# A change to a kernel

A Trainium2 kernel in raw Bass. Each change is traced through the code before it is run; then its result is given, and at the end why.

## The inputs

From the reference program:

~~~python
D_MODEL = 1024
BATCH = 1
SEQ = 512
DEPTH = 1
HEAD_DIM = 64
N_ATTN_HEADS = 8
ATTN_WIDTH = N_ATTN_HEADS * HEAD_DIM
N_CONV_GROUPS = 8
CONV_WIDTH = D_MODEL - ATTN_WIDTH
CONV_K = 3
IN_WIDTH = 3 * ATTN_WIDTH + 3 * CONV_WIDTH
DILATED_BRANCHES = ((128, 1), (512, 4), (2048, 16))
MAX_HALF = max(w // 2 for w, _ in DILATED_BRANCHES)
Q_BLOCK = 128
N_EXPERTS = 32
TOP_K = 4
D_FF = D_MODEL
SWIGLU_ALPHA = 1.702
SWIGLU_LIMIT = 7.0
EXPERT_BLOCK = 256
RMS_EPS = 1e-5
NEG_INF = -1e30
kernel_name = "hybrid_dilated_attn_shortconv_moe_encoder"
_drawn_inputs = setup_inputs
def setup_inputs(seed: int = 0) -> dict:
    key = jax.random.key(seed)
    ks = jax.random.split(key, 16)
    f32 = jnp.float32
    def gain(k, n):
        return jnp.ones((DEPTH, n), f32) + 0.02 * jax.random.normal(k, (DEPTH, n), f32)
    return {
        "x": jax.random.normal(ks[0], (BATCH, SEQ, D_MODEL), f32),
        "mix_norm_g": gain(ks[1], D_MODEL),
        "w_in": jax.random.normal(ks[2], (DEPTH, D_MODEL, IN_WIDTH), f32) * D_MODEL ** -0.5,
        "conv_w": jax.random.normal(ks[3], (DEPTH, CONV_K, CONV_WIDTH), f32) * CONV_K ** -0.5,
        "attn_out_norm_g": gain(ks[4], ATTN_WIDTH),
        "conv_out_norm_g": gain(ks[5], CONV_WIDTH),
        "w_out": jax.random.normal(ks[6], (DEPTH, D_MODEL, D_MODEL), f32) * D_MODEL ** -0.5,
        "ffn_norm_g": gain(ks[7], D_MODEL),
        "w_router": jax.random.normal(ks[8], (DEPTH, D_MODEL, N_EXPERTS), f32) * D_MODEL ** -0.5,
        "b_router": 0.01 * jax.random.normal(ks[9], (DEPTH, N_EXPERTS), f32),
        "w_gate_up": jax.random.normal(ks[10], (DEPTH, N_EXPERTS, D_MODEL, 2 * D_FF), f32) * D_MODEL ** -0.5,
        "b_gate_up": 0.01 * jax.random.normal(ks[11], (DEPTH, N_EXPERTS, 2 * D_FF), f32),
        "w_down": jax.random.normal(ks[12], (DEPTH, N_EXPERTS, D_FF, D_MODEL), f32) * D_FF ** -0.5,
        "b_down": 0.01 * jax.random.normal(ks[13], (DEPTH, N_EXPERTS, D_MODEL), f32),
        "final_norm_g": jnp.ones((D_MODEL,), f32) + 0.02 * jax.random.normal(ks[14], (D_MODEL,), f32),
    }
def setup_inputs(seed=0):
    import zlib
    import numpy as np
    out = dict(_drawn_inputs(seed))
    spreads = {}
    factors = {'b_gate_up': 8.0, 'b_down': 8.0, 'final_norm_g': 2.873}
    for name, (base, spread) in spreads.items():
        noise = np.random.default_rng([zlib.crc32(name.encode()), seed]).standard_normal(out[name].shape)
        drawn = base * np.exp(spread * noise) if base else spread * noise
        out[name] = __import__('jax').numpy.asarray(drawn.astype(out[name].dtype))
    for name, factor in factors.items():
        out[name] = (out[name] * factor).astype(out[name].dtype)
    return out
~~~

## The kernel

This version passes the check below. Parts that the changes do not touch are left out, as marked.

~~~python
from contextlib import ExitStack
import math
import concourse.bass as bass
from concourse import mybir
P = 128
F32 = mybir.dt.float32
F32R = mybir.dt.float32r
I32 = mybir.dt.int32
U32 = mybir.dt.uint32
ALU = mybir.AluOpType
ACT = mybir.ActivationFunctionType
AX = mybir.AxisListType
SEQ, D_MODEL = 512, 1024
TT = SEQ // P
KD = D_MODEL // P
# ... lines 16 to 24 left out
CHUNK = 2048
RAW_FRONT, SPLIT_FRONT = 4, 2
# ... lines 27 to 57 left out
def build(nc, x, mix_norm_g, w_in, conv_w, attn_out_norm_g, conv_out_norm_g, w_out, ffn_norm_g,
# ... lines 59 to 68 left out
    def sb(name, shape, dt=F32):
        return ctx.enter_context(nc.sbuf_tensor(name, shape, dt))
    def sem(name):
        return ctx.enter_context(nc.semaphore(name))
    def overlay(offset, *tensors):
        with ExitStack() as c:
            if offset:
                c.enter_context(nc.sbuf_tensor(f"before_{tensors[0][0]}", [P, offset // 4], F32))
            got = [c.enter_context(nc.sbuf_tensor(n, s, d)) for n, s, d in tensors]
        return got if len(got) > 1 else got[0]
    with ctx:
        raw01 = sb("raw01", [P, RAW_FRONT, CHUNK])
        with ExitStack() as front_only:
            hi01 = front_only.enter_context(nc.sbuf_tensor("hi01", [P, SPLIT_FRONT, CHUNK], F32R))
            lo01 = front_only.enter_context(nc.sbuf_tensor("lo01", [P, SPLIT_FRONT, CHUNK], F32R))
        with ExitStack() as lists_only:
# ... lines 85 to 87 left out
            first_xT = lists_only.enter_context(nc.sbuf_tensor("first_xT", [P, KD, TILE], F32))
# ... lines 89 to 91 left out
        g_mix = sb("g_mix", [P, KD])
        g_merge = sb("g_merge", [P, KD])
        sq_t = sb("sq_t", [P, 2, SEQ])
        g_ffn, g_ffn_8 = sb("g_ffn", [P, KD]), sb("g_ffn_8", [P, KD])
# ... lines 96 to 102 left out
        ss_s = sb("ss_s", [P, TT, KD])
# ... lines 104 to 113 left out
        w_r = sb("w_r", [P, KD, E])
        b_r = sb("b_r", [P, E])
        K, W = 1024, 896
        merged = overlay(0, ("merged", [P, KD, SEQ], F32))
        sq_x, sq_odd = overlay(0, ("sq_x", [P, D_MODEL], F32), ("sq_odd", [P, D_MODEL], F32))
        xnT_hi, xnT_lo = overlay(16 * K, ("xnT_hi", [P, KD, SEQ], F32R), ("xnT_lo", [P, KD, SEQ], F32R))
# ... lines 120 to 133 left out
        mT_hi, mT_lo = overlay(16 * K, ("mT_hi", [P, KD, SEQ], F32R), ("mT_lo", [P, KD, SEQ], F32R))
        x1 = overlay(48 * K, ("x1", [P, TT, D_MODEL], F32))
        x1T = overlay(64 * K, ("x1T", [P, KD, SEQ], F32))
# ... lines 137 to 155 left out
        xT, aT, x_got = overlay(16 * K, ("xT", [P, KD, TILE], F32), ("aT", [P, KD, TILE], F32),
# ... lines 157 to 163 left out
                                     ("b_gu", [P, 2, QUARTER], F32), ("raw_a", [P, 2, CHUNK], F32),
                                     ("raw_e", [P, 1, CHUNK], F32))
        g_fin_row = overlay(92 * K, ("g_fin_row", [P, D_MODEL], F32))
        with ExitStack() as expert_banks:
            gu_bank = expert_banks.enter_context(nc.psum_tensor("gu_bank", [P, GROUPS, 512], F32))
            first_gu_bank = expert_banks.enter_context(nc.psum_tensor("first_gu_bank", [P, GROUPS, 512], F32))
        with ExitStack() as final_banks:
            fin_bank = final_banks.enter_context(nc.psum_tensor("fin_bank", [P, 8, 512], F32))
        bank = [ctx.enter_context(nc.psum_tensor(f"bank{i}", [P, 512], F32)) for i in range(8)]
        x_loaded = [sem(f"x_loaded{u}") for u in range(TT // 2)]
        ss_odd_ready = sem("ss_odd_ready")
        x_again = sem("x_again")
        params_loaded = sem("params_loaded")
        g_mix_loaded = sem("g_mix_loaded")
        front_loaded = [sem(f"front_loaded{i}") for i in range(RAW_FRONT)]
        consts_made = sem("consts_made")
        bits_ready, bias_ready = sem("bits_ready"), sem("bias_ready")
        ident_cleared, ident_made = sem("ident_cleared"), sem("ident_made")
        log_m_made, first_bias_ready = sem("log_m_made"), sem("first_bias_ready")
        pool_step, dve_step, act_step = sem("pool_step"), sem("dve_step"), sem("act_step")
        ss_x_ready, var_x_ready, std_x_ready = sem("ss_x_ready"), sem("var_x_ready"), sem("std_x_ready")
        rstd_x_ready, x_scaled, ones_made = sem("rstd_x_ready"), sem("x_scaled"), sem("ones_made")
        xT_turned, xnT_hi_ready, xnT_lo_ready = sem("xT_turned"), sem("xnT_hi_ready"), sem("xnT_lo_ready")
        front_hi, front_lo, mix_half_used = sem("front_hi"), sem("front_lo"), sem("mix_half_used")
        first_loaded = [sem("first_loaded0"), sem("first_loaded1")]
        first_hi, first_lo = sem("first_hi"), sem("first_lo")
        sq_attn_added, sq_conv_added = sem("sq_attn_added"), sem("sq_conv_added")
        proj_ready, proj_hi_ready, proj_taken = sem("proj_ready"), sem("proj_hi_ready"), sem("proj_taken")
        scores_ready, scores_taken = sem("scores_ready"), sem("scores_taken")
        max_ready, exp_ready, probs_ready = sem("max_ready"), sem("exp_ready"), sem("probs_ready")
        probs_turned, pT_act_ready, pT_dve_ready = sem("probs_turned"), sem("pT_act_ready"), sem("pT_dve_ready")
        pair_ready, pair_taken = sem("pair_ready"), sem("pair_taken")
        sq_attn_ready, sq_attn_summed = sem("sq_attn_ready"), sem("sq_attn_summed")
        conv_ready = sem("conv_ready")
        sq_conv_ready, sq_conv_summed = sem("sq_conv_ready"), sem("sq_conv_summed")
        var_g_ready, std_g_ready = sem("var_g_ready"), sem("std_g_ready")
        mT_hi_ready, mT_lo_ready = sem("mT_hi_ready"), sem("mT_lo_ready")
        mix_ready, mix_taken = sem("mix_ready"), sem("mix_taken")
        x1_turned, x1T_act_ready, x1T_dve_ready = sem("x1_turned"), sem("x1T_act_ready"), sem("x1T_dve_ready")
        router_ready = sem("router_ready")
        ss_1_ready, var_1_ready, std_1_ready, rstd_1_ready = (
            sem("ss_1_ready"), sem("var_1_ready"), sem("std_1_ready"), sem("rstd_1_ready"))
        xn_scaled, xn_stored = sem("xn_scaled"), sem("xn_stored")
        w_r_ready, x1_stored = sem("w_r_ready"), [sem(f"x1_stored{t}") for t in range(TT)]
        gate_shift_ready, gate_exp_ready = sem("gate_shift_ready"), sem("gate_exp_ready")
        mask_summed = sem("mask_summed")
        mask_ready, rank_ready, counts_ready = sem("mask_ready"), sem("rank_ready"), sem("counts_ready")
        iota_n_made, pick_ready = sem("iota_n_made"), sem("pick_ready")
        first_xT_act_ready, first_xT_dve_ready = sem("first_xT_act_ready"), sem("first_xT_dve_ready")
        slots_made, lists_summed, lists_taken = sem("slots_made"), sem("lists_summed"), sem("lists_taken")
        entry_made, entry_ready = sem("entry_made"), sem("entry_ready")
        extra_ready = sem("extra_ready")
        lists_emptied, lists_ready, lists_held = sem("lists_emptied"), sem("lists_ready"), sem("lists_held")
        b_gu_loaded, b_dn_loaded = sem("b_gu_loaded"), sem("b_dn_loaded")
        b_gu_spread, b_dn_spread = sem("b_gu_spread"), sem("b_dn_spread")
        w_loaded = [sem(f"w_loaded{i}") for i in range(RAW)]
        w_used = sem("w_used")
        gather_list_loaded, x_gathered = sem("gather_list_loaded"), sem("x_gathered")
        x_got_cleared = sem("x_got_cleared")
        y_shared_added = sem("y_shared_added")
        got_turned, x_turned, x_gained = sem("got_turned"), sem("x_turned"), sem("x_gained")
        rows_q_made = sem("rows_q_made")
        gu_taken, gate_clamped, lin_clamped = sem("gu_taken"), sem("gate_clamped"), sem("lin_clamped")
        sig_ready, lin_gated, act_ready = sem("sig_ready"), sem("lin_gated"), sem("act_ready")
        aT_ready, b_row_cleared = sem("aT_ready"), sem("b_row_cleared")
        y_taken, y_ready, y_half_taken = sem("y_taken"), sem("y_ready"), sem("y_half_taken")
        y_most_taken = sem("y_most_taken")
        scatter_list_loaded, y_stored = sem("scatter_list_loaded"), sem("y_stored")
        g_fin_loaded = sem("g_fin_loaded")
        token_row_made, last_list_taken = sem("token_row_made"), sem("last_list_taken")
        last_token_made, last_pick_made, fin_ready = sem("last_token_made"), sem("last_pick_made"), sem("fin_ready")
        fin_half_ready = sem("fin_half_ready")
        sum_ready = sem("sum_ready")
        sum_loaded = [sem(f"sum_loaded{t}") for t in range(TT)]
        ss_f_ready, var_f_ready, std_f_ready = sem("ss_f_ready"), sem("var_f_ready"), sem("std_f_ready")
        rstd_f_ready, out_ready, out_stored = sem("rstd_f_ready"), sem("out_ready"), sem("out_stored")
        def raw_slot(m):
            return raw_slots(m, 1)
        def raw_slots(m, n):
            for ring in (raw01, raw_a, raw_b, raw_d, raw_e, raw_c):
                if m < ring.shape[1]:
                    return ring[:, m:m + n, :].rearrange("p two n -> p (two n)")
                m -= ring.shape[1]
        TWO_AT = (0, 2, 4, 6, 10)
        def starts_two(m):
            return m >= RAW and m % RAW in TWO_AT
        def ends_two(m):
            return m >= RAW and m % RAW - 1 in TWO_AT
        ONCE = 6
        def place(m):
            if ONCE <= m < ONCE + 2:
                return raw_once[:, m - ONCE, :]
            return raw_slot(m % RAW)
        def gu_chunk(n, i):
            return i if n == 0 else n * JOB - DN_CHUNKS + i
        def dn_chunk(n, i):
            return n * JOB + 2 * GU_CHUNKS + i
        def last_dn_chunk(i):
            return FIRST * JOB - DN_CHUNKS + i
        def later(first, b, step):
            return first if isinstance(b, int) and b == 0 else b * step + first
        assert BODY * JOB == TURNS * RAW
        def expert(j):
            return j % E if isinstance(j, int) else j & (E - 1)
        def round_(j):
            return j // E if isinstance(j, int) else j >> (E.bit_length() - 1)
        def fixed(eng, value):
            return value if isinstance(value, int) else eng.snap(eng.to_reg(value))
        def job_no(eng, n, b):
            return fixed(eng, later(n, b, BODY))
        def turns_of(eng, b):
            return [fixed(eng, later(16 * (turn + 1), b, 16 * TURNS)) for turn in range(TURNS + 2)]
        def is_split(i):
            return next(c[0] for n, c in enumerate(chunks) if i < first_tile[n + 1]) == "qk"
        def conv_tile(c):
            return [t for i in range(N_IN) if chunks[i][0] == "conv" for t in range(first_tile[i], first_tile[i + 1])][c]
        def m_hi(k):
            return first_hi_m[:, k, :] if k < 2 else mT_hi[:, k, :]
        def m_lo(k):
            return first_lo_m[:, k, :] if k < 2 else mT_lo[:, k, :]
        def splits_to(i):
            return sum(is_split(n) for n in range(i + 1))
        def front_loads(s):
            return 32 * (s // RAW_FRONT + (s % RAW_FRONT != 0))
        def first_half(ring, n):
            return ring[:, 0, :].rearrange("p (k two n) -> p k two n", k=KD, two=2)[:, :, n, :]
        def bodies(eng):
            eng.wait_ge(extra_ready, 1)
            extra = eng.value_load(extra_sb[0:1, 0:1], min_val=0, max_val=ROUNDS - 1)
            jobs = extra * E + (E - FIRST + BODY - 1)
            return eng.snap(jobs if BODY == 1 else (jobs * 171) >> 9)
        def wait_used(eng, s):
            if s < N_IN:
                eng.wait_ge(proj_ready, first_tile[s + 1])
            elif (s - N_IN) % 2 == 0:
                eng.wait_ge(mix_half_used, (s - N_IN) // 2 + 1)
            else:
                eng.wait_ge(mix_ready, 2 * TT * ((s - N_IN) // 2 + 1))
        def by_half(rows):
            return rows.rearrange("p two n -> p (two n)").rearrange("p (h two n) -> p h two n", h=2, two=2)
        def by_token(columns):
            return columns.rearrange("q (t p) -> q p t", t=TT)
        def in_fours(columns):
            return columns.rearrange("q (p t) -> q p t", t=TT)
        def turn_bank(t, g):
            return bank[2 * t + g] if t < TT - 1 else bank[g]
        PAIRS, ADDED = TT // 2, TT - 1
        LOGIT_BANK, RANK_BANK, COUNT_BANK, LIST_BANK, PICK_BANK = (2, 4), 3, 1, 0, 6
        block = ctx.enter_context(nc.Block())
        @block.sync
        def _(sp):
            for u in range(PAIRS):
                sp.dma_start(x_sb[:, 2 * u:2 * u + 2, :],
                             x[0].rearrange("(p t) n -> p t n", t=TT)[:, 2 * u:2 * u + 2, :]).then_inc(x_loaded[u], 16)
            w_in_v = w_in[0].rearrange("(k p) n -> p k n", p=P)
            for s in range(N_FRONT):
                if s >= RAW_FRONT:
                    sp.wait_ge(front_hi, s - RAW_FRONT + 1)
                    sp.wait_ge(front_lo, s - RAW_FRONT + 1)
                slot = raw01[:, s % RAW_FRONT, :]
                for n in range(2):
                    if s < N_IN:
                        c = chunks[s][1 + n]
                        src = w_in_v[:, :, c * P:(c + 1) * P]
                        dst = slot.rearrange("p (k two n) -> p k two n", k=KD, two=2)[:, :, n, :]
                    else:
                        c = 2 * (s - N_IN) + n
# ... lines 331 to 348 left out
            def wait_slot(m, b, turns):
# ... lines 350 to 357 left out
                elif m == RAW_FRONT:
# ... lines 359 to 362 left out
                elif m == ONCE + 2:
                    sp.wait_ge(lists_emptied, 16)
                elif m == ONCE:
                    sp.wait_ge(mT_lo_ready, KD)
                elif m == RAW_FRONT + 6:
                    sp.wait_ge(router_ready, PAIRS)
            def load_early(m):
                if m < GU_CHUNKS:
                    load_first_gu(m)
                else:
                    load_gu(expert(1), m - gu_chunk(1, 0), m, 0, [])
            def job(n, b=0, first=0):
                j, turns = job_no(sp, n, b), turns_of(sp, b)
                e, before_e = fixed(sp, expert(j)), fixed(sp, expert(j - 1))
                for i in range(first, GU_CHUNKS):
                    load_gu(e, i, gu_chunk(n, i), b, turns)
                for i in range(0, DN_CHUNKS, 2):
                    load_dn(before_e, i, dn_chunk(n - 1, i), b, turns, 2)
            def store_x1(t):
                sp.wait_ge(mix_taken, TT * 2 + 2 * t + 2)
                sp.dma_start(sum_rows[t * P:(t + 1) * P, :], x1[:, t, :]).then_inc(x1_stored[t], 16)
            def store_xn(t):
                sp.wait_ge(xn_scaled, t + 1)
                sp.dma_start(xn_rows[t * P:(t + 1) * P, :], xn[:, t, :]).then_inc(xn_stored, 16)
            for m in (0, 1, 4, 5, 8, 9, 6, 7, 2, 3):
                load_early(m)
            for t in range(TT - 1):
                store_x1(t)
            store_xn(0)
            store_xn(1)
            store_x1(TT - 1)
            load_early(10)
            load_early(11)
            store_xn(2)
            store_xn(3)
            job(1, 0, RAW - gu_chunk(1, 0))
            count = bodies(sp)
            with sp.Fori(0, count) as b:
                for n in range(FIRST, FIRST + BODY):
                    job(n, b)
            turns = turns_of(sp, count)
            last_e = fixed(sp, expert(later(FIRST - 1, count, BODY)))
            for i in range(DN_CHUNKS):
                load_dn(last_e, i, last_dn_chunk(i), count, turns)
            sp.wait_ge(extra_ready, 1)
            sp.wait_ge(lists_ready, 16 * TT * TOPK)
            sp.dma_start(g_fin_row[:, :], final_norm_g.partition_broadcast(P)).then_inc(g_fin_loaded, 16)
            stored = fixed(sp, later((FIRST - 1) * 16, count, BODY * 16))
            used = fixed(sp, later(gu_chunk(FIRST - 1, GU_CHUNKS - 1) + 1, count, BODY * JOB))
            sp.wait_ge(y_stored, stored)
            sp.wait_ge(w_used, used)
            for t in range(TT):
                sp.dma_start(raw01[:, t, 0:D_MODEL], sum_rows[t * P:(t + 1) * P, :]).then_inc(sum_loaded[t], 16)
            for t in range(ADDED):
                sp.wait_ge(out_ready, t + 1)
                sp.dma_start(out[0, t * P:(t + 1) * P, :], raw01[:, t, 0:D_MODEL]).then_inc(out_stored, 16)
            for n in range(2):
                cols = slice(n * 512, (n + 1) * 512)
                sp.wait_ge(out_ready, ADDED + n + 1)
                sp.dma_start(out[0, ADDED * P:TT * P, cols], raw01[:, ADDED, cols]).then_inc(out_stored, 16)
            sp.wait_ge(out_stored, 16 * (TT + 1))
        @block.gpsimd
        def _(pool):
            steps = 0
            def made(ins):
                nonlocal steps
                steps += 1
                ins.then_inc(pool_step, 1)
                pool.wait_ge(pool_step, steps)
            pool.memset(ones[:, :], 1.0).then_inc(ones_made, 1)
            pool.memset(ident[:, :], 0.0).then_inc(ident_cleared, 1)
            made(pool.iota(diff[:, 0:1], pattern=[[0, 1]], base=0, channel_multiplier=1))
            def bias(h):
                slope = 2.0 ** (-8.0 * (h + 1) / HEADS)
                pool.wait_ge(scores_taken, h // 2 * 2 * TT)
                made(pool.tensor_scalar(bias_h[:, h % 2, :], absd[:, :], -slope * HEAD_DIM ** 0.5, None, ALU.mult))
                pool.tensor_tensor(bias_h[:, h % 2, :], bias_h[:, h % 2, :], log_m[:, :], ALU.add)\
                    .then_inc(bias_ready, 1)
            per_p = [(g_merge[:, 0:NA], attn_out_norm_g[0].rearrange("(k p) -> p k", p=P)),
                     (g_merge[:, NA:KD], conv_out_norm_g[0].rearrange("(k p) -> p k", p=P)),
                     (g_ffn[:, :], ffn_norm_g[0].rearrange("(k p) -> p k", p=P)),
                     (g_ffn_8[:, :], ffn_norm_g[0].rearrange("(p k) -> p k", p=P)),
                     (conv_c[:, 0, :], conv_w[0, 0].rearrange("(k p) -> p k", p=P)),
                     (conv_c[:, 1, :], conv_w[0, 1].rearrange("(k p) -> p k", p=P)),
                     (conv_c[:, 2, :], conv_w[0, 2].rearrange("(k p) -> p k", p=P)),
                     (b_r[:, :], b_router[0].partition_broadcast(P)),
                     (w_r[:, :, :], w_router[0].rearrange("(k p) e -> p k e", p=P))]
            for dst, src in per_p:
                pool.dma_start(dst, src, allow_slow_non_contiguous=True).then_inc(params_loaded, 16)
            pool.wait_ge(xnT_lo_ready, KD)
            pool.iota(diff[:, :], pattern=[[-1, W]], base=(TT - 1) * P, channel_multiplier=1).then_inc(consts_made, 1)
            pool.memset(z_sb[:, :], 0.0).then_inc(consts_made, 1)
            def convolve(c):
                dst = merged[:, NA + c, :]
                pool.wait_ge(proj_taken, conv_tile(CONV_DONE[c]) + 1)
                made(pool.tensor_tensor(z_sb[:, 1:SEQ + 1], gc_sb[:, :], u_sb[:, c % 2, :], ALU.mult))
                made(pool.tensor_scalar(dst, z_sb[:, 0:SEQ], conv_c[:, 0, c:c + 1], None, ALU.mult))
                for i in (1, 2):
                    made(pool.tensor_scalar(tap[:, :], z_sb[:, i:SEQ + i], conv_c[:, i, c:c + 1], None, ALU.mult))
                    made(pool.tensor_tensor(dst, dst, tap[:, :], ALU.add))
                pool.tensor_tensor(dst, dst, gb_sb[:, :], ALU.mult).then_inc(conv_ready, 1)
                pool.wait_ge(conv_ready, c + 1)
            pool.wait_ge(params_loaded, 16 * 9)
            pool.wait_ge(bits_ready, 3)
            pool.wait_ge(log_m_made, 1)
            for h in range(2, HEADS):
                bias(h)
                if h == 5:
                    convolve(0)
            for c in range(1, NC_ - 1):
                convolve(c)
            pool.wait_ge(scores_ready, HEADS * TT)
            for t in range(TT):
                pool.dma_start(x1[:, t, :], x[0, t * P:(t + 1) * P, :]).then_inc(x_again, 16)
            pool.wait_ge(pair_ready, NA)
            pool.memset(b_row[:, :, :], 0.0).then_inc(b_row_cleared, 1)
            made(pool.memset(empty[:, :], NONE))
            pool.dma_start(lists.rearrange("(p r) c -> p (r c)", p=P), empty[:, :]).then_inc(lists_emptied, 16)
            pool.iota(iota_e[:, :], pattern=[[1, E]], base=0, channel_multiplier=0,
                      allow_small_or_imprecise_dtypes=True).then_inc(consts_made, 1)
            pool.iota(token[:, :], pattern=[[P, TT]], base=-NONE, channel_multiplier=1,
                      allow_small_or_imprecise_dtypes=True).then_inc(consts_made, 1)
            made(pool.memset(before[:, :], 1.0))
            pool.affine_select(out=before[:, :], in_=before[:, :], compare_op=ALU.is_gt, fill=0.0, base=0,
                               pattern=[[1, P]], channel_multiplier=-1).then_inc(consts_made, 1)
            made(pool.memset(entry[:, :, :], 0))
            pool.iota(entry[:, :, 0].bitcast(I32), pattern=[[P, TT], [0, TOPK]], base=0, channel_multiplier=1)\
                .then_inc(entry_made, 1)
            wait_used(pool, N_FRONT - 1)
            pool.iota(iota_n[:, :], pattern=[[1, ENGINES], [ENGINES, RUN]], base=0, channel_multiplier=0,
                      allow_small_or_imprecise_dtypes=True).then_inc(iota_n_made, 1)
            pool.memset(x_got[:, :, :], 0.0).then_inc(x_got_cleared, 1)
            last_token = pool.to_reg(SEQ - 1)
            last_quarter = pool.to_reg(COLS * SEQ - 1)
            xn_quarters = xn_rows.rearrange("s (c n) -> (s c) n", c=COLS)
            def list_at(j):
                return fixed(pool, j * 2)
            def take_list(dst, words, at, done):
                pool.tensor_copy(dst[0:TILE, 0:words], lists_sb[0:TILE, bass.ds(at, words)]).then_inc(done, 1)
            def gather(j):
                at, taken = fixed(pool, j), fixed(pool, j)
                if not (isinstance(j, int) and j == 1):
                    turned = fixed(pool, j - 1)
                    pool.wait_ge(x_gathered, j * 16 * GROUPS - 16 * GROUPS)
                pool.tensor_copy(gather_list[:, 0:GROUPS].unsqueeze(2), rows_q[:, :, bass.ds(at, 1)])\
                    .then_inc(gather_list_loaded, 1)
                pool.wait_ge(xn_stored, 16 * TT)
                pool.wait_ge(gather_list_loaded, taken)
                if not (isinstance(j, int) and j == 1):
                    pool.wait_ge(x_turned, turned)
                gather_rows()
            def gather_rows():
                for r in range(GROUPS):
                    pool.indirect_dma_start(out=x_got[:, r, :], out_offset=None, in_=xn_quarters,
                                            in_offset=bass.IndirectOffsetOnAxis(ap=gather_list[:, r:r + 1], axis=0),
                                            bounds_check=last_quarter, oob_is_err=False).then_inc(x_gathered, 16)
            def scatter(j, after):
                pool.wait_ge(y_ready, fixed(pool, j + 1))
                then = after()
                for t in range(TT):
                    pool.wait_ge(x1_stored[t], 16)
                pool.indirect_dma_start(out=sum_rows, in_=y_out[0:TILE, :], in_offset=None,
                                        out_offset=bass.IndirectOffsetOnAxis(ap=scatter_list[0:TILE, 0:1], axis=0),
                                        bounds_check=last_token, oob_is_err=False,
                                        compute_op=ALU.add).then_inc(y_stored, 16)
                return then
            def spread_dn():
                pool.partition_broadcast(b_dn[:, 0:D_FF], b_dn[0:1, 0:D_FF]).then_inc(b_dn_spread, 1)
            def take_scatter_list(j, at):
                if not (isinstance(j, int) and j == 0):
# ... lines 533 to 592 left out
        def _(act):
# ... lines 594 to 597 left out
            for u in range(PAIRS):
                both = slice(2 * u, 2 * u + 2)
                act.wait_ge(x_loaded[u], 16)
# ... lines 601 to 606 left out
            def split_front(s):
# ... lines 608 to 610 left out
                act.activation(hi01[:, s % SPLIT_FRONT, :], raw01[:, s % RAW_FRONT, :], ACT.Copy)\
                   .then_inc(front_hi, 1)
            def split_first(n):
                act.wait_ge(first_loaded[n], 16)
                act.activation(first_half(hi01, n), first_half(raw01, n), ACT.Copy)\
                   .then_inc(first_hi if n == 0 else front_hi, 1)
            split_first(0)
            act.wait_ge(g_mix_loaded, 16)
            for k in range(KD):
                act.wait_ge(xT_turned, k + 1)
                act.activation(in_fours(xnT_hi[:, k, :]), by_token(bank[k][:, :]), ACT.Copy, scale=g_mix[:, k:k + 1])\
                   .then_inc(xnT_hi_ready, 1)
            split_first(1)
            split_front(1)
            def take(s, n):
# ... lines 626 to 628 left out
                act.wait_ge(proj_ready, i + 1)
# ... lines 630 to 705 left out
            for k in range(NA, KD):
# ... lines 707 to 796 left out
        def _(dve):
# ... lines 798 to 849 left out
            def square_odd(u):
                t = 2 * u + 1
                dve.wait_ge(x_loaded[u], 16)
# ... lines 853 to 880 left out
            def split_front(s):
# ... lines 882 to 885 left out
                dve.tensor_tensor(lo01[:, s % SPLIT_FRONT, :], raw01[:, s % RAW_FRONT, :],
                                  hi01[:, s % SPLIT_FRONT, :], ALU.subtract).then_inc(front_lo, 1)
            def split_first(n):
                dve.wait_ge(first_loaded[n], 16)
                dve.wait_ge(first_hi if n == 0 else front_hi, 1)
                dve.tensor_tensor(first_half(lo01, n), first_half(raw01, n), first_half(hi01, n), ALU.subtract)\
                   .then_inc(first_lo if n == 0 else front_lo, 1)
            split_first(0)
            dve.wait_ge(g_mix_loaded, 16)
            for k in range(KD):
                dve.wait_ge(xnT_hi_ready, k + 1)
                dve.scalar_tensor_tensor(in_fours(xnT_lo[:, k, :]), by_token(bank[k][:, :]), g_mix[:, k:k + 1],
                                         in_fours(xnT_hi[:, k, :]), ALU.mult, ALU.subtract).then_inc(xnT_lo_ready, 1)
            split_first(1)
            split_front(1)
            def take(s, n):
                i, kind = first_tile[s] + n, chunks[s][0]
                if kind == "conv":
# ... lines 904 to 908 left out
                    dve.wait_ge(proj_ready, i + 1)
                    dve.tensor_copy(dst, bank[i % 2][:, :]).then_inc(proj_taken, 1)
                    return
                if kind == "v":
                    dve.wait_ge(proj_ready, i + 1)
# ... lines 914 to 1026 left out
            for k in range(NA, KD):
# ... lines 1028 to 1039 left out
            for k in range(KD):
# ... lines 1041 to 1049 left out
            def take_x1T(t):
                dve.wait_ge(x1_turned, 2 * t + 2)
                dve.tensor_copy(x1T[:, TT:KD, t * P:(t + 1) * P],
# ... lines 1053 to 1138 left out
            dve.tensor_tensor(first_xT[:, TT:KD, :],
                              bank[PICK_BANK + 1][:, 0:TT * TILE].rearrange("p (k n) -> p k n", k=TT),
                              g_ffn[:, TT:KD].unsqueeze(2).to_broadcast([P, TT, TILE]), ALU.mult)\
# ... lines 1142 to 1212 left out
            def turn_got(j, gathered):
                dve.wait_ge(x_gathered, gathered)
                dve.transpose(xT[:, :, :].rearrange("p k (r t) -> p k r t", r=GROUPS),
                              x_got[:, :, :].rearrange("p r (f k) -> p k r f", k=KD)).then_inc(x_turned, 1)
            def gain_got(j):
                dve.wait_ge(x_turned, j)
                dve.tensor_tensor(xT[:, :, :], xT[:, :, :], g_ffn_8[:, :].unsqueeze(2).to_broadcast([P, KD, TILE]),
# ... lines 1220 to 1229 left out
            def turn_act(j, used):
                dve.wait_ge(act_ready, j + 1)
                for i in range(DN_CHUNKS):
                    if not (isinstance(j, int) and j == 0):
                        dve.wait_ge(w_used, used[i])
                    dve.transpose(aT[:, 2 * i:2 * i + 2, :].rearrange("p k (r t) -> p k r t", r=GROUPS),
                                  lin_in[:, :, :].rearrange("p r (f k) -> p k r f", k=KD)[:, 2 * i:2 * i + 2])\
# ... lines 1237 to 1284 left out
            clamp(0, GU_CHUNKS)
            gate(0)
            turn_act(0, 0)
            def job(n, b=0, last=False):
                j = job_no(dve, n, b)
                gu_loads = fixed(dve, j * 16 + 16)
                dve.wait_ge(b_gu_loaded, gu_loads)
                done = [fixed(dve, later(dn_chunk(n - 1, i) + 1, b, BODY * JOB)) for i in range(DN_CHUNKS)]
                spread_gu()
                gathered, turned = fixed(dve, j * 16 * GROUPS + 16 * GROUPS), fixed(dve, j + 1)
                clamp(j, later(gu_chunk(n, GU_CHUNKS - 1) + 1, b, BODY * JOB))
                turn_got(j + 1, gathered)
                gain_got(turned)
                gate(j)
                turn_act(j, done)
                if last:
                    take_y(j - 1, done[-1])
                else:
                    take_y_wide(j - 1, done[-1])
            job(1)
            count = bodies(dve)
            whole = dve.snap(count - 1)
            with dve.Fori(0, whole) as b:
                job(FIRST, b)
            job(FIRST, whole, last=True)
            end = fixed(dve, later(FIRST, count, BODY))
            dve.wait_ge(last_list_taken, 1)
            dve.tensor_copy(last_token[0:TILE, :], last_list[0:TILE, 0:1]).then_inc(last_token_made, 1)
            dve.wait_ge(last_token_made, 1)
            dve.wait_ge(token_row_made, 1)
            dve.tensor_scalar(last_pick[0:TILE, :], token_row[0:TILE, :], last_token[0:TILE, 0:1],
                              last_list[0:TILE, 1:2].bitcast(F32), ALU.is_equal, ALU.mult).then_inc(last_pick_made, 1)
            take_y(end - 1, later(FIRST * JOB, count, BODY * JOB), 6)
            dve.wait_ge(g_fin_loaded, 16)
            def add_last(t):
                dve.wait_ge(sum_loaded[t], 16)
                dve.wait_ge(fin_ready, t + 1)
                row = raw01[:, t, 0:D_MODEL].rearrange("p (two n) -> p two n", two=2)
                dve.tensor_tensor(row, row, fin_bank[:, 2 * t:2 * t + 2, :], ALU.add).then_inc(sum_ready, 1)
            dve.wait_ge(sum_loaded[0], 16)
            dve.wait_ge(fin_half_ready, 1)
            dve.tensor_tensor(raw01[:, 0, 0:512], raw01[:, 0, 0:512], fin_bank[:, 0, :], ALU.add)
            dve.wait_ge(fin_ready, 1)
            dve.tensor_tensor(raw01[:, 0, 512:1024], raw01[:, 0, 512:1024], fin_bank[:, 1, :], ALU.add)\
               .then_inc(sum_ready, 1)
            for t in range(TT):
                if t + 1 < ADDED:
                    add_last(t + 1)
                dve.wait_ge(ss_f_ready, t + 1)
                dve.tensor_scalar(std_f[:, t:t + 1], ss_f[:, t:t + 1], 1.0 / D_MODEL, EPS, ALU.mult, ALU.add)\
                   .then_inc(var_f_ready, 1)
                dve.wait_ge(std_f_ready, t + 1)
                dve.reciprocal(rstd_f[:, t:t + 1], std_f[:, t:t + 1]).then_inc(rstd_f_ready, 1)
                dve.wait_ge(rstd_f_ready, t + 1)
                row = raw01[:, t, 0:D_MODEL]
                total = row if t < ADDED else fin_bank[:, 2 * t:2 * t + 2, :].rearrange("p two n -> p (two n)")
                if t < ADDED:
                    dve.scalar_tensor_tensor(row, total, rstd_f[:, t:t + 1], g_fin_row[:, :], ALU.mult, ALU.mult)\
                       .then_inc(out_ready, 1)
                else:
                    for n in range(2):
                        cols = slice(n * 512, (n + 1) * 512)
                        dve.scalar_tensor_tensor(row[:, cols], total[:, cols], rstd_f[:, t:t + 1], g_fin_row[:, cols],
                                                 ALU.mult, ALU.mult).then_inc(out_ready, 1)
        @block.tensor
        def _(pe):
            def product(dst, a_hi, a_lo, b_hi, b_lo, start, stop):
                pe.matmul(dst, a_hi, b_hi, start=start, stop=False)
                pe.matmul(dst, a_hi, b_lo, start=False, stop=False)
                return pe.matmul(dst, a_lo, b_hi, start=False, stop=stop)
            def keep_clock(n, b=5):
                for _ in range(n):
                    pe.matmul(bank[b][:, 0:P], ones[:, :], ones[:, :], start=True, stop=True)
            pe.wait_ge(ones_made, 1)
            keep_clock(18)
            for t in range(TT):
                if t == 0:
                    pe.wait_ge(ident_made, P // GROUP)
                pe.wait_ge(x_scaled, t + 1)
                for k in range(KD):
                    ins = pe.transpose(bank[k][:, t * P:(t + 1) * P], x_sb[:, t, k * P:(k + 1) * P], ident[:, :])
                    if t == TT - 1:
                        ins.then_inc(xT_turned, 1)
            def project(s, n, first=0, last=KD):
                i = first_tile[s] + n
                if i == 0:
                    pe.wait_ge(first_lo, 1)
                elif n == 0 or i == 1:
                    pe.wait_ge(front_lo, s + 1)
                if i >= 2:
                    pe.wait_ge(proj_taken, i - 1)
                hi = hi01[:, s % 2, :].rearrange("p (k n) -> p k n", k=KD)
                lo = lo01[:, s % 2, :].rearrange("p (k n) -> p k n", k=KD)
                for k in range(first, last):
                    if i == 0:
                        pe.wait_ge(xnT_lo_ready, k + 1)
                    if chunks[s][0] == "v":
                        cols = slice(n * P, (n + 1) * P)
                        ins = product(bank[i % 2][:, 0:2 * P], xnT_hi[:, k, cols], xnT_lo[:, k, cols],
                                      hi[:, k, :], lo[:, k, :], k == 0, k == KD - 1)
                    else:
                        cols = slice(n * P, (n + 1) * P)
                        ins = product(bank[i % 2][:, :], hi[:, k, cols], lo[:, k, cols],
                                      xnT_hi[:, k, :], xnT_lo[:, k, :], k == 0, k == KD - 1)
                if last == KD:
                    ins.then_inc(proj_ready, 1)
            for s in range(3):
                for n in range(tiles_of[s]):
                    project(s, n)
            def attend(p):
                if p:
                    pe.wait_ge(pair_taken, p)
                pe.wait_ge(pT_act_ready, (p + 1) * TT)
                pe.wait_ge(pT_dve_ready, (p + 1) * TT)
                for c in range(TT):
                    for half in range(2):
                        h = 2 * p + half
                        ins = pe.matmul(bank[6][half * HEAD_DIM:(half + 1) * HEAD_DIM, :],
                                        v_sb[:, c, h * HEAD_DIM:(h + 1) * HEAD_DIM], pT[:, half, c, :],
                                        start=c == 0, stop=c == TT - 1)
                ins.then_inc(pair_ready, 1)
            def sum_squares(group, added, summed):
                pe.wait_ge(added, NA - 1)
                for t in range(TT):
                    ins = pe.matmul(bank[7][:, 2 * t + group:2 * t + group + 1],
                                    sq_sb[:, group, t * P:(t + 1) * P], ones[:, 0:1], start=True, stop=True)
                ins.then_inc(summed, 1)
            halves = [slice(HEAD_DIM * half, HEAD_DIM * (half + 1)) for half in range(2)]
            def score(p, t):
                if p or t:
                    pe.wait_ge(scores_taken, (p * TT + t) * 2)
                q = slice(t * P, (t + 1) * P)
                for a, b, start, stop in ((qk_hi, qk_hi, True, False), (qk_hi, qk_lo, False, False),
                                          (qk_lo, qk_hi, False, True)):
                    for half, rows in enumerate(halves):
                        ins = pe.matmul(bank[2 + half][:, :], a[rows, p % 2, 0, q], b[rows, p % 2, 1, :],
                                        start=start, stop=stop)
                        if stop:
                            ins.then_inc(scores_ready, 1)
            def turn_probs(h, s=None, n=0):
                pe.wait_ge(probs_ready, (h + 1) * TT)
                for c in range(TT):
                    if c == 2 and s is not None:
                        project(s, n, 0, KD // 2)
                    if h * TT + c >= 2:
                        pe.wait_ge(pT_act_ready if c % 2 == 0 else pT_dve_ready, (h * TT + c) // 2)
                    for t in range(TT):
                        ins = pe.transpose(bank[4 + c % 2][:, t * P:(t + 1) * P], probs[h % 2][:, t, c * P:(c + 1) * P],
                                           ident[:, :])
                    ins.then_inc(probs_turned, 1)
                if s is not None:
                    project(s, n, KD // 2, KD)
            pe.wait_ge(ones_made, 1)
            for p in range(NA):
                s = 3 + 2 * p
                pe.wait_ge(proj_taken, first_tile[[0, 3, 5, 7][p]] + 2)
                for t in range(TT):
                    score(p, t)
                    project(s, 0, 2 * t, 2 * t + 2)
                if p:
                    attend(p - 1)
                project(s, 1)
                if p == 0:
                    project(s + 1, 0)
                    turn_probs(0, s + 1, 1)
                    turn_probs(1)
                else:
                    turn_probs(2 * p, s + 1, 0)
                    turn_probs(2 * p + 1, s + 1, 1)
            project(N_IN - 1, 0)
            attend(NA - 1)
            project(N_IN - 1, 1)
            def turn_x1(t):
                pe.wait_ge(mix_taken, 2 * TT + 2 * t + 2)
                if t == TT - 1:
                    pe.wait_ge(x1T_act_ready, 1)
                    pe.wait_ge(x1T_dve_ready, 1)
                for g in range(2):
                    for k in range(TT):
# ... lines 1464 to 1466 left out
            def route(p):
                for k in range(KD):
                    if k == 0:
                        pe.wait_ge(x1T_act_ready, 2 * p + 2)
                    elif k == TT:
                        pe.wait_ge(x1T_dve_ready, 2 * p + 2)
                    tokens = x1T[:, k, 2 * p * P:2 * (p + 1) * P].rearrange("p (t n) -> p t n", t=2)
                    for c in range(COLS):
                        rows = slice(c * GROUP, (c + 1) * GROUP)
                        ins = pe.matmul(bank[LOGIT_BANK[p]][rows, 0:2 * E], w_r[:, k, :], tokens[:, :, rows],
                                        start=k == 0, stop=k == KD - 1)
                ins.then_inc(router_ready, 1)
            for half in range(2):
# ... lines 1480 to 1482 left out
                for c in range(2):
# ... lines 1484 to 1486 left out
                    for t in range(TT):
                        for n in range(2):
# ... lines 1489 to 1503 left out
                            for i in range(2):
                                k, q, cols = 4 * half + 2 * c + i, slice(t * P, (t + 1) * P), \
                                    slice(i * D_MODEL + n * 512, i * D_MODEL + (n + 1) * 512)
                                ins = product(bank[b][:, :], m_hi(k)[:, q], m_lo(k)[:, q], hi01[:, s % 2, cols],
                                              lo01[:, s % 2, cols], c == 0 and i == 0, c == 1 and i == 1)
# ... lines 1509 to 1570 left out
            def down(m, i, loads, first_bank=4):
# ... lines 1572 to 1574 left out
                for h in range(2):
                    k = 2 * i + h
                    first, last = k == 0, k == KD - 1
# ... lines 1578 to 1596 left out
            for i in range(GU_CHUNKS):
                if i < GU_CHUNKS // 2:
                    pe.wait_ge(first_xT_act_ready, i + 1)
                elif i == GU_CHUNKS // 2:
# ... lines 1601 to 1685 left out
~~~

## The check

Each version is built for the chip and then run in the instruction-level simulator with its race detector on. The run must end, and the outputs must be finite and agree with the reference within bounds. A version can fail by a data race, a semaphore race, a deadlock, NaN or inf, wrong values, a read of memory that it has not written, or a refusal by the build. The simulator fills memory that was never written with NaN and refuses most reads of bytes that still belong to an earlier tile.

## Change 1, to the kernel above

~~~diff
--- before.py
+++ after.py
@@ -447,6 +447,7 @@
                      (conv_c[:, 2, :], conv_w[0, 2].rearrange("(k p) -> p k", p=P)),
                      (b_r[:, :], b_router[0].partition_broadcast(P)),
                      (w_r[:, :, :], w_router[0].rearrange("(k p) e -> p k e", p=P))]
+            pool.wait_ge(x_loaded[PAIRS - 1], 16)
             for dst, src in per_p:
                 pool.dma_start(dst, src, allow_slow_non_contiguous=True).then_inc(params_loaded, 16)
             pool.wait_ge(xnT_lo_ready, KD)
@@ -1365,19 +1366,34 @@
                     ins = pe.transpose(bank[k][:, t * P:(t + 1) * P], x_sb[:, t, k * P:(k + 1) * P], ident[:, :])
                     if t == TT - 1:
                         ins.then_inc(xT_turned, 1)
+            def project_first():
+                hi, lo = (w[:, 0, :].rearrange("p (k n) -> p k n", k=KD) for w in (hi01, lo01))
+                def by_lo(k):
+                    pe.wait_ge(xnT_lo_ready, k + 1)
+                    return pe.matmul(bank[0][:, :], hi[:, k, 0:P], xnT_lo[:, k, :], start=False, stop=k == KD - 1)
+                for k in range(KD):
+                    pe.wait_ge(xnT_hi_ready, k + 1)
+                    if k == 0:
+                        pe.wait_ge(first_hi, 1)
+                    pe.matmul(bank[0][:, :], hi[:, k, 0:P], xnT_hi[:, k, :], start=k == 0, stop=False)
+                    if k == 0:
+                        pe.wait_ge(first_lo, 1)
+                    pe.matmul(bank[0][:, :], lo[:, k, 0:P], xnT_hi[:, k, :], start=False, stop=False)
+                    if k > 0:
+                        by_lo(k - 1)
+                by_lo(KD - 1).then_inc(proj_ready, 1)
             def project(s, n, first=0, last=KD):
                 i = first_tile[s] + n
                 if i == 0:
-                    pe.wait_ge(first_lo, 1)
-                elif n == 0 or i == 1:
+                    project_first()
+                    return
+                if n == 0 or i == 1:
                     pe.wait_ge(front_lo, s + 1)
                 if i >= 2:
                     pe.wait_ge(proj_taken, i - 1)
                 hi = hi01[:, s % 2, :].rearrange("p (k n) -> p k n", k=KD)
                 lo = lo01[:, s % 2, :].rearrange("p (k n) -> p k n", k=KD)
                 for k in range(first, last):
-                    if i == 0:
-                        pe.wait_ge(xnT_lo_ready, k + 1)
                     if chunks[s][0] == "v":
                         cols = slice(n * P, (n + 1) * P)
                         ins = product(bank[i % 2][:, 0:2 * P], xnT_hi[:, k, cols], xnT_lo[:, k, cols],
~~~

### Trace

1. The diff, hunk by hunk.
 - Hunk 1, gpsimd: adds `pool.wait_ge(x_loaded[PAIRS - 1], 16)` before the nine `per_p` loads. It touches semaphore `x_loaded[1]`.
 - Hunk 2a, tensor: adds `project_first()`. It uses `hi01`/`lo01` slot 0, `xnT_hi`, `xnT_lo`, `bank[0]`, and the semaphores `xnT_hi_ready`, `xnT_lo_ready`, `first_hi`, `first_lo` and `proj_ready`.
 - Hunk 2b: `project` with i == 0 now calls `project_first()` and returns. The old `pe.wait_ge(first_lo, 1)` ahead of everything is gone, and `elif` becomes `if`.
 - Hunk 2c: the old per-k `pe.wait_ge(xnT_lo_ready, k + 1)` ahead of all three products of a k is gone.

2. Hunk 1: can the new wait hang? PAIRS = TT // 2 = 2, so the semaphore is `x_loaded[1]`. Its increment is `.then_inc(x_loaded[u], 16)` on the sync engine, in the first loop of that queue with no wait ahead of it. The value reaches 16 with no help from gpsimd. ACT and DVE wait for the same 16. A wait consumes nothing, and one DMA alone increments this semaphore in the printed lines, so 16 means that the whole transfer has landed, as the DMA page of the Trainium skill states. The wait closes on that increment.

3. Hunk 1: does the delay of the parameter loads starve anyone? `params_loaded` still receives 9 × 16, and gpsimd's own wait is `pool.wait_ge(params_loaded, 16 * 9)`. `g_mix_loaded` is a separate semaphore and is not in `per_p`. The x loads do not depend on any parameter. The loads are later, and no cycle forms.

4. Hunk 2b: indices. For s = 0, n = 0, i = first_tile[0] + 0 = 0. Old destination: `bank[i % 2]` = bank[0], all 512 columns. New destination: `bank[0][:, :]`. The old non-"v" weights were `hi[:, k, cols]` with cols = 0:P; the new ones are `hi[:, k, 0:P]`. The slot was `s % 2` = 0 and is now `w[:, 0, :]`. The shapes are the same, [P, P] by [P, 512], dtype F32R on both sides. The operands stay legal. For `project(0, 1)`, i = 1: the condition `n == 0 or i == 1` holds and it waits `front_lo` >= 1, as before. For later tiles the condition equals the old `elif`.

5. Hunk 2a: sums and flags. Sequence by hand:
 - k = 0: hi·xnT_hi[0] with start=True; lo·xnT_hi[0]; no `by_lo`.
 - k = 1: hi·xnT_hi[1]; lo·xnT_hi[1]; then `by_lo(0)` with stop = False.
 - k = 4: hi·xnT_hi[4]; lo·xnT_hi[4]; `by_lo(3)`.
 - k = 7: hi·xnT_hi[7]; lo·xnT_hi[7]; `by_lo(6)`.
 - After the loop `by_lo(7)` has stop = True and increments `proj_ready`.
 That is 8 × 3 = 24 matmuls, the same set of products as before. One start comes first and covers all 512 columns. The PSUM page says that the first matmul clears the written bits of its bank and later ones accumulate. All later ones target the same bank, so the sum is complete. `proj_ready` rises once, on the last matmul, and matmuls complete in program order by the TensorE page.

6. Are the operands written before they are read? `xnT_hi[k]` is written by ACT with `.then_inc(xnT_hi_ready, 1)`, and the PE waits for k + 1. `xnT_lo[k]` is written by DVE with `xnT_lo_ready`, and `by_lo(k)` waits for k + 1. `hi01` first half 0 is written by ACT and raises `first_hi`, waited for at k = 0. `lo01` first half 0 is written by DVE and raises `first_lo`, waited for before the first read of `lo`. `first_half(ring, 0)` covers, for each k, the first P of 2P columns, which is `hi[:, k, 0:P]`. Every input is covered.

7. Semaphores: `xnT_hi_ready` is raised by ACT alone in the printed lines, once per k, so a wait for k + 1 can be met only by that ACT instruction. `first_hi` and `first_lo` each get one increment from n == 0. Adding another waiter on them changes nothing for the others. No increment depends on the PE making progress here: ACT's k loop waits for `xT_turned`, whose eight increments come from transposes issued before `project`. No deadlock.

8. The destination: who else still uses bank[0] when the first matmul starts? The transposes put `x` transposed into `bank[k][:, t * P:(t + 1) * P]` for k = 0..7, so bank[0] holds the k = 0 block. It has two readers:
 - ACT: `act.activation(in_fours(xnT_hi[:, k, :]), by_token(bank[k][:, :]), ...)`, k = 0, then `xnT_hi_ready` = 1.
 - DVE: `dve.wait_ge(xnT_hi_ready, k + 1)` then `dve.scalar_tensor_tensor(in_fours(xnT_lo[:, k, :]), by_token(bank[k][:, :]), ...)`, k = 0, then `xnT_lo_ready` = 1.
 The old code waited `xnT_lo_ready` >= 1 before its first matmul, which meant that both readers were done. The new code's waits before `pe.matmul(bank[0][:, :], ..., start=k == 0, stop=False)` at k = 0 are `xnT_hi_ready` >= 1 and `first_hi` >= 1.

9. Does some other wait order the DVE read ahead? `first_hi` comes from ACT's `split_first(0)`, ahead of ACT's k loop, so it says nothing about DVE's k = 0 read. `first_lo` is raised by DVE's `split_first(0)`, which sits before DVE's k loop in program order, so it precedes the bank[0] read and cannot cover it; besides, it is waited for after the first matmul. The earliest wait that covers the DVE read is `pe.wait_ge(xnT_lo_ready, 1)` inside `by_lo(0)`, reached at k = 1 after four matmuls into bank[0]. Nothing orders the DVE read of bank[0] with the PE write of bank[0].

10. Is it only a theoretical gap? Both the DVE read and the first PE matmul are released by the same event, `xnT_hi_ready` reaching 1. `first_hi` is already there, since ACT issued it earlier in its FIFO. The two therefore tend to run together on the same 2 KiB bank across all four quadrants. The PSUM page states that a TensorE write and a VectorE read on one bank and quadrant at once raise a collision. In addition the DVE reads `by_token(bank[0])` over all 512 columns while the matmul overwrites them, so `xnT_lo[:, 0, :]` could take partial sums as x.

11. Do other banks suffer? Tile 1 goes to bank[1], with `front_lo` >= 1 first. DVE raises that in `split_first(1)`, issued after its whole k loop, and its queue is strict FIFO. The waits of DVE's k loop and that `split_first(1)` keep bank[1] as before. The fault is confined to bank[0].

12. Weighing. The gpsimd wait, the accumulation order, the operands and the counts close. The bank[0] write against the DVE k = 0 read is unordered on every schedule, since no semaphore path exists, and a race detector meets it at the first projection matmul. Wrong values in `xnT_lo[0]` would be a consequence that shows only at the output, later than the race. The forecast is a data race on PSUM bank[0] between the first projection matmul and the DVE read that makes `xnT_lo[:, 0, :]`.

Verdict before the run: it fails with a data race (chance of passing: 3 in 100).

### Result

The version failed with a data race.

~~~text
PsumBankConflict: PSUM bank conflict (core 0): PE WRITE(bank0) and the earlier DVE READ(bank0) both use PSUM bank 0, partitions 0-31, and nothing orders them: the earlier instruction is DVE instruction #25 and engine PE is only synchronized with DVE instructions through #23.
Prior Instruction I-1182 : DVE TensorScalarPtr wait:S[xnT_hi_ready]>=1 out=[dt.float32r@xnT_lo_set:[[4096, 128], [1, 512]]] in=[dt.float32@bank0_set:[[512, 128], [1, 128], [128, 4]], dt.float32@g_mix_set:[[8, 128], [1, 1]], dt.float32r@xnT_hi_set:[[4096, 128], [1, 512]]] op0=AluOpType.mult reverse0=False op1=AluOpType.subtract reverse1=False apply_transpose=False is_tensor_scalar_addr=False is_scalar_tensor_tensor=True is_tensor_tensor_scan=False negate_second_output=False  update:S[xnT_lo_ready]++1
Current Instruction I-2172 :  PE Matmult wait:S[first_hi]>=1 out=[dt.float32@bank0_set:[[512, 128], [1, 512]]] in=[dt.float32r@xnT_hi_set:[[4096, 128], [1, 512]], dt.float32r@hi01_set:[[4096, 128], [1, 128]]] start_tensor_calc=True stop_tensor_calc=False tile_size=(128, 128) tile_position=(0, 0) 
~~~

## Trying a fix

Steps 8 and 9 found it: DVE #25, I-1182, is the k = 0 read, while PE knows DVE only through #23 at matmul I-2172. The repair needs `xnT_lo_ready` >= 1 before that matmul; every other bank also holds an unread transpose, so moving the tile gains nothing.

~~~diff
--- before.py
+++ after.py
@@ -1376,4 +1376,5 @@
                     if k == 0:
                         pe.wait_ge(first_hi, 1)
+                        pe.wait_ge(xnT_lo_ready, 1)
                     pe.matmul(bank[0][:, :], hi[:, k, 0:P], xnT_hi[:, k, :], start=k == 0, stop=False)
                     if k == 0:
~~~

The increment to 1 comes from the DVE instruction that reads bank[0], so its completion now precedes the first write. For k >= 1 the two hi products still go ahead of that k's low part. DVE's k loop waits on ACT and loads, never on a projection, so no cycle forms. Counts and space stay unchanged. The remaining risk is a fault in a left-out line, such as a later consumer that relied on the old order. Chance of passing: 94 in 100.

The patched version passed the check.

The run confirms that waiting for `xnT_lo_ready` >= 1 before the first matmul cures the fault; the patched version was not run on a chip. It gives up the overlap of the k = 0 matmuls with DVE's read of bank 0 and keeps the new order of the products; from k = 1 on the two products with `xnT_hi` still go ahead of the wait for that k's low part. The gpsimd wait passed along with it but was not tested alone. The printed lines show no further place to mend.

## Why change 1 failed

The deciding rule is in the PSUM page of the Trainium skill: accesses of two engines to one bank and quadrant must be ordered. Before the change, `pe.wait_ge(xnT_lo_ready, k + 1)` stood ahead of all three products of a k. It looked like a mere operand wait, but at k = 0 it also protected the bank.

On a chip. The two instructions can overlap, and an overlap raises `PSUM_COLLISION` and mostly gives the reader wrong data. A chip was not run.

The trace in hindsight. Step 8 decided it by listing the two readers of bank 0 and comparing them with the new waits, and step 9 closed the other paths. Recounted: four matmuls are issued before `by_lo(0)`, and 24 in all. The failing run stopped at the race, so it did not test step 3 on the gpsimd wait. The patched version passed with that wait and with the order of sums of step 5 in place. The corrupted `xnT_lo[:, 0, :]` of step 10 is likely, not shown by a run.

To carry over. When a semaphore wait is moved later because its data is needed later, check whether it also released the destination: list every earlier read or write of the destination, counting in PSUM any access by another engine to the same bank and quadrant, and find what orders each one before the first write.
